# A change to a kernel

A Trainium2 kernel in raw Bass. Each change is traced through the code before it is run; then its result is given, and at the end why.

## The inputs

From the reference program:

~~~python
D_MODEL = 1024
BATCH = 1
SEQ = 256
DEPTH = 2
DEC_BATCH = 1
DEC_SEQ = 64
PAST_LEN = 512
CHUNK = 64
N_EVEN = (DEPTH + 1) // 2
N_ODD = DEPTH // 2
EPS = 1e-6
A_HEADS = 8
A_HEAD_DIM = 64
A_W = A_HEADS * A_HEAD_DIM
IDX_HEADS = 4
IDX_DIM = 64
TOPK_MAX = 256
Q_BLOCK = 64
N_BUCKETS = 32
MAX_DISTANCE = 128
B_HEADS = 4
B_KEY_DIM = 64
B_VAL_DIM = 128
B_KW = B_HEADS * B_KEY_DIM
B_VW = B_HEADS * B_VAL_DIM
B_GATE_RANK = 16
B_GATE_TAU = 16.0
C_HEADS = 8
C_HEAD_DIM = 128
C_W = C_HEADS * C_HEAD_DIM
CONV_WIDTH = 4
CONV_CH = 3 * C_W
D_FF = 2816
EVEN_SIZES = (A_W, A_W, A_W, IDX_HEADS * IDX_DIM, IDX_DIM, IDX_HEADS, B_KW, B_KW, B_VW, B_VW, B_GATE_RANK)
EVEN_IN = 3 * A_W + IDX_HEADS * IDX_DIM + IDX_DIM + IDX_HEADS + 2 * B_KW + 2 * B_VW + B_GATE_RANK
ODD_SIZES = (CONV_CH, C_W, C_HEADS, C_HEADS)
ODD_IN = CONV_CH + C_W + 2 * C_HEADS
kernel_name = 'streaming_dsa_gla_gdn_macaron_step'
~~~

The reference program's inputs, by name, type and shape:

~~~text
x_prompt: float32 [1, 256, 1024]
x_sample: float32 [1, 64, 1024]
cache_attn_k: float32 [1, 1, 512, 8, 64]
cache_attn_v: float32 [1, 1, 512, 8, 64]
cache_idx_k: float32 [1, 1, 512, 64]
state_gla: float32 [1, 1, 4, 64, 128]
state_delta: float32 [1, 1, 8, 128, 128]
state_conv: float32 [1, 1, 3, 3072]
ffn_norm: float32 [2, 2, 1024]
ffn_w_gate: float32 [2, 2, 1024, 2816]
ffn_w_up: float32 [2, 2, 1024, 2816]
ffn_w_down: float32 [2, 2, 2816, 1024]
mix_norm: float32 [2, 1024]
ev_w_in: float32 [1, 1024, 3412]
ev_q_norm: float32 [1, 64]
ev_k_norm: float32 [1, 64]
rel_bias: float32 [32, 8]
ev_gate_w2: float32 [1, 16, 256]
ev_gate_b2: float32 [1, 256]
ev_gla_norm: float32 [1, 128]
ev_w_out: float32 [1, 1024, 1024]
od_w_in: float32 [1, 1024, 4112]
od_conv_w: float32 [1, 4, 3072]
od_a_log: float32 [1, 8]
od_dt_bias: float32 [1, 8]
od_norm: float32 [1, 128]
od_w_out: float32 [1, 1024, 1024]
~~~

## The kernel

This version passes the check below. Parts that the changes do not touch are left out, as marked.

~~~python
from contextlib import ExitStack
import concourse.bass as bass
from concourse import mybir
ALU = mybir.AluOpType
ACT = mybir.ActivationFunctionType
F32 = mybir.dt.float32
F32R = mybir.dt.float32r
AX = mybir.AxisListType.X
P = 128
D = 1024
KT = D // P
TP, TS = 256, 64
# ... lines 13 to 19 left out
FT = FF // P
# ... lines 21 to 33 left out
N_BUCKETS, MAX_DIST = 32, 128
# ... lines 35 to 59 left out
def bucket_runs():
    def bucket(rel):
        n, half = abs(rel), N_BUCKETS // 2
        exact = half // 2
        if n >= exact:
            j = max(j for j in range(half - exact + 1) if n ** exact >= exact ** exact * (MAX_DIST // exact) ** j)
            n = min(half - 1, exact + j)
        return n + (half if rel > 0 else 0)
# ... lines 68 to 75 left out
def build(nc, I, O):
    with ExitStack() as ctx:
# ... lines 78 to 97 left out
        gu, _ = place("gu", 2, 2048)
# ... lines 99 to 111 left out
        w_parts = rounded("w_parts", RB_at + (KT + FT) * T, 2, 2, FT * P)
# ... lines 113 to 261 left out
        def head_rows(par):
            return slice(par * CH, (par + 1) * CH)
        def by_head(b):
            return bank(b)[:, 0:C_PAIRS * CH].rearrange("p (a t) -> p a t", a=C_PAIRS)
        def key_unit(u):
            return slice(u % NCH * CH, (u % NCH + 1) * CH)
# ... lines 268 to 309 left out
        gu_loaded = [sem("gu_loaded0"), sem("gu_loaded1")]
# ... lines 311 to 316 left out
        hi_done, lo_done, h_hi_done = sem("hi_done"), sem("lo_done"), sem("h_hi_done")
# ... lines 318 to 326 left out
        gains_in, y_out, x_in = sem("gains_in"), sem("y_out"), [sem("x_in0"), sem("x_in1"), sem("x_in2")]
        scratch = nc.dram_tensor("bias_rows", (A_H, REL_N), F32, kind="Internal").ap()
        def gu_source(n):
            slot = gu[:, n % 2, :]
            for f in range(4):
                if GU_FFN[f] <= n < GU_FFN[f] + FT:
                    g = n - GU_FFN[f]
                    return [(slot[:, j * 1024:(j + 1) * 1024].rearrange("p (k c) -> p k c", k=KT),
                             ffn_w(I[name], f)[:, :, g * P:(g + 1) * P])
                            for j, name in enumerate(("ffn_w_gate", "ffn_w_up"))]
            if GU_EV <= n < GU_EV + len(EV_LOADS):
                tiles = EV_LOADS[n - GU_EV]
                w = I["ev_w_in"][0].rearrange("(k p) c -> p k c", p=P)
                if tiles[1][0] == tiles[0][0] + P:
                    dst = slot.rearrange("p (k c) -> p k c", k=KT)
                    src = w[:, :, tiles[0][0]:tiles[0][0] + 256]
                    return [(dst[:, 4 * j:4 * j + 4, :], src[:, 4 * j:4 * j + 4, :]) for j in range(2)]
                return [(slot.rearrange("p (k c) -> p k c", k=KT)[:, :, 128 * j:128 * j + w_],
                         w[:, :, c0:c0 + w_]) for j, (c0, w_) in enumerate(tiles)]
            t = OD_TILES[2 * (n - GU_OD)]
            dst = slot.rearrange("p (k c) -> p k c", k=KT)
            src = I["od_w_in"][0].rearrange("(k p) c -> p k c", p=P)[:, :, t * P:t * P + 256]
            return [(dst[:, 4 * j:4 * j + 4, :], src[:, 4 * j:4 * j + 4, :]) for j in range(2)]
        def ffn_w(w, f):
            return w[f // 2, f % 2].rearrange("(k p) c -> p k c", p=P)
        def dn_source(n):
            for f in range(4):
                if DN_FFN[f] <= n < DN_FFN[f] + KT:
                    m = n - DN_FFN[f]
                    return (dn[:, n % 2, :].rearrange("p (k c) -> p k c", k=FT),
                            ffn_w(I["ffn_w_down"], f)[:, :, m * P:(m + 1) * P])
# ... lines 358 to 363 stand in the diff
            for f in range(4):
                if GU_FFN[f] <= n < GU_FFN[f] + FT:
                    return lo_done, halves_before(f, n - GU_FFN[f] + 1)
            return mix_lo, mix_halves(n) + 4
        def mix_halves(n):
            return 4 * (n - GU_EV) if n < GU_OD else 2 * N_EV + 4 * (n - GU_OD)
        def dn_free(n):
            for f in range(4):
                if DN_FFN[f] <= n < DN_FFN[f] + KT:
                    return lo_done, halves_before(f, FT + n - DN_FFN[f] + 1)
            if n < DN_EV + 4:
                return wo_lo, 2 * (n - DN_EV + 1)
            return wo_lo, 8 + 2 * (n - DN_OD + 1)
        X_FFN = [0, 16, 24, 40]
        X_EV, X_OD = 8, 32
        NORM_FFN = [0, 2, 3, 5]
        NORM_EV, NORM_OD = 1, 4
# ... lines 381 to 393 left out
        def _(sp):
            def load_gu(n):
                if n >= 2:
                    sp.wait_ge(*gu_free(n - 2))
                for dst, src in gu_source(n):
                    sp.dma_start(dst, src).then_inc(gu_loaded[n % 2], 16)
            def load_dn(n):
                if n >= 2:
                    sp.wait_ge(*dn_free(n - 2))
                dst, src = dn_source(n)
                sp.dma_start(dst, src).then_inc(dn_loaded[n % 2], 16)
            def load_caches():
                sp.dma_start(kcn, I["cache_attn_k"][0, 0].rearrange("(t p) h d -> p t (h d)", p=P)).then_inc(caches_in, 16)
                sp.dma_start(vcache, I["cache_attn_v"][0, 0].rearrange("(t p) h d -> p t (h d)", p=P)).then_inc(caches_in, 16)
                sp.dma_start(ipn, I["cache_idx_k"][0, 0].rearrange("(t p) d -> p t d", p=P)).then_inc(caches_in, 16)
                sp.dma_start(Sg5,
                             I["state_gla"][0, 0].rearrange("(a b) d e -> a (b d) e", b=2).rearrange("a q e -> q a e")).then_inc(caches_in, 16)
                sp.dma_start(w2[0:B_RANK, :], I["ev_gate_w2"][0]).then_inc(caches_in, 16)
            def ffn(f, following):
                wg, wu = ffn_w(I["ffn_w_gate"], f), ffn_w(I["ffn_w_up"], f)
                with sp.Fori(1, FT // 2) as i:
                    for slot in range(2):
                        sp.wait_ge(lo_done, halves_before(f, slot - 1) + 4 * i)
                        for j, w in enumerate((wg, wu)):
                            dst = gu[:, slot, j * 1024:(j + 1) * 1024].rearrange("p (k c) -> p k c", k=KT)
                            sp.dma_start(dst, w[:, :, bass.ds(256 * i + P * slot, P)]).then_inc(gu_loaded[slot], 16)
                load_dn(DN_FFN[f])
                load_dn(DN_FFN[f] + 1)
                if f == 0:
                    load_caches()
                if following is not None:
                    load_gu(following)
                    load_gu(following + 1)
                wd = ffn_w(I["ffn_w_down"], f)
                with sp.Fori(1, KT // 2) as i:
                    for slot in range(2):
                        sp.wait_ge(lo_done, halves_before(f, FT + slot - 1) + 4 * i)
                        sp.dma_start(dn[:, slot, :].rearrange("p (k c) -> p k c", k=FT),
                                     wd[:, :, bass.ds(256 * i + P * slot, P)]).then_inc(dn_loaded[slot], 16)
# ... lines 433 to 439 stand in the diff
            for l in range(2, len(EV_LOADS)):
                load_gu(GU_EV + l)
            load_gu(GU_FFN[1])
            load_gu(GU_FFN[1] + 1)
            sp.wait_ge(gu_done, GU_EV + len(EV_LOADS))
            load_dn(DN_EV)
            sp.wait_ge(s["k_ready"], 4)
            load_dn(DN_EV + 1)
            load_dn(DN_EV + 2)
            load_dn(DN_EV + 3)
            ffn(1, GU_FFN[2])
            sp.wait_ge(x_upd, X_FFN[1] + 2)
            sp.wait_ge(out_sem, 16 * 8)
            sp.dma_start(Sd[:, 1, :, :], I["state_delta"][0, 0].rearrange("h d e -> d h e")).then_inc(caches_in, 16)
            for at, c0, width in ((0, 4 * D, 16), (16, 4 * D, 16), (32, 4 * D + C_H, C_H)):
                sp.dma_start(wab[:, :, at:at + width],
                             I["od_w_in"][0].rearrange("(k p) c -> p k c", p=P)[:, :, c0:c0 + width]).then_inc(small_in, 16)
            ffn(2, GU_OD)
            for l in range(2, 16):
                load_gu(GU_OD + l)
            load_gu(GU_FFN[3])
            load_gu(GU_FFN[3] + 1)
            sp.wait_ge(gu_done, GU_OD + 16)
            load_dn(DN_OD)
            sp.wait_ge(o["t_pe"], 5 * NCH)
# ... lines 465 to 468 left out
            def store(dst, src):
                sp.dma_start(dst, src).then_inc(y_out, 16)
            y_rows = O["y_prompt"][0].rearrange("(i p) d -> p i d", p=P)
            for evacs, c0, c1 in ((11, 0, 512), (14, 512, 896)):
                sp.wait_ge(pro_evac, evacs)
                store(y_rows[:, :, c0:c1], ytok[:, :, c0:c1])
                store(O["y_sample"][0][:, c0:c1], ysample[0:TS, c0:c1])
            sp.wait_ge(pro_evac, 16)
            store(y_rows[:, :, 896:D], ytok[:, :, 896:D])
        @block.tensor
        def _(pe):
            mm, tr = pe.matmul, pe.transpose
            def prologue():
                pe.wait_ge(consts, 1)
                for i in range(3):
                    pe.wait_ge(x_in[i], 16)
                    rows = P if i < 2 else TS
                    for half in range(2):
                        for k in range(4):
                            ins = tr(bank(2 * i + half)[:, k * P:k * P + rows],
                                     xnat[0:rows, i, (4 * half + k) * P:(4 * half + k + 1) * P], ident[0:rows, 0:rows])
# ... lines 490 to 494 left out
                tr(bank(6)[:, 54:150], rs[0:96, P:2 * P], ident[0:96, 0:96])
                tr(bank(6)[:, 150:222], rs[0:72, 2 * P:3 * P], ident[0:72, 0:72]).then_inc(pro_pe, 1)
            def norm(r):
                if r == 0:
                    pe.wait_ge(pro_evac, 8)
                    pe.wait_ge(first_total, 1)
                    mm(bank(6, T), ones[:, :], squares[:, 0, :], start=True, stop=False)
                    mm(bank(6, T), ones[:, :], squares[:, 1, :], start=False, stop=True).then_inc(norm_sum, 1)
                    return
                pe.wait_ge(total_ready, r)
                mm(bank(6, T), ones[:, :], total, start=True, stop=True).then_inc(norm_sum, 1)
            def block_product(out, slot, at, hi, lo, first, last):
                w_hi, w_lo = w_parts[:, slot, 0, at:at + P], w_parts[:, slot, 1, at:at + P]
                mm(out, w_hi, hi, start=first, stop=False)
                mm(out, w_hi, lo, start=False, stop=False)
                return mm(out, w_lo, hi, start=False, stop=last)
            def ffn(f):
# ... lines 512 to 519 stand in the diff
                                                h_lo[:, k, :], k == 0, k == KT - 1)
                        ins.then_inc(done, 1)
                def down(slot, m, i):
                    pe.wait_ge(x_upd, X_FFN[f] + 1 + m + 2 * i)
                    for k in range(FT):
                        if k % (FT // 2) == 0:
                            pe.wait_ge(lo_done, halves_before(f, FT + m) + 1 + k // (FT // 2) + 4 * i)
                        if m == KT - 1 and k == FT // 2:
                            turn_out(1)
                        if type(i) is int and m == 0 and k in (0, FT - 1):
                            pe.wait_ge(act_split, FT * (f + 1) + 2 - (k == 0))
                        ins = block_product(bank(4 + slot, T), slot, k * P, act_hi[:, k * T:(k + 1) * T],
                                            act_lo[:, k * T:(k + 1) * T], k == 0, k == FT - 1)
                    ins.then_inc(dn_done, 1)
                gate_up(0, 0, 0)
                norm(NORM_FFN[f])
                gate_up(1, 1, 0)
                with pe.Fori(1, FT // 2) as i:
# ... lines 538 to 560 left out
            def project_out(base_dn, base_x, wo, lo_before, out_hi, out_lo, first):
                for m in range(KT):
# ... lines 563 to 567 left out
                    for i in range(KT):
                        k = (first + i) % KT
# ... lines 570 to 687 left out
            def weigh(b, out, rrow, done=None):
                for p in range(IDX_PAIRS):
                    ins = mm(out, dwi[:, 2 * b + p, :], rrow(p), start=(p == 0), stop=(p == 1))
                if done is not None:
                    ins.then_inc(done, 1)
# ... lines 693 to 722 left out
            def token_rows(name, banks_, src, done):
# ... lines 724 to 730 left out
            def gla_and_attention():
# ... lines 732 to 762 left out
                def gla_outputs(half):
# ... lines 764 to 766 left out
                    for u in range(5 * half, 5 * half + 5):
# ... lines 768 to 775 left out
                    if half:
# ... lines 777 to 810 left out
                def values(b):
# ... lines 812 to 818 left out
                    for p in range(A_PAIRS):
                        for kt in kts:
                            w = min(P, nk - kt * P)
                            for par in range(2):
                                head = slice(p * P + par * CH, p * P + (par + 1) * CH)
# ... lines 824 to 849 left out
                def values_sample(e):
# ... lines 851 to 854 left out
                    for kt in range(5):
                        for par in range(2):
                            head = slice(p * P + par * CH, p * P + (par + 1) * CH)
# ... lines 858 to 952 left out
            def gate_rows(half):
                if half == 0:
# ... lines 955 to 958 left out
                for h in range(4):
                    ins = mm(bank(4 + h, T), ident[0:C_H, 4 * half + h:4 * half + h + 1].to_broadcast([C_H, P]),
# ... lines 961 to 1066 left out
            def recurrence():
# ... lines 1068 to 1099 left out
                def state_change(n_, h):
# ... lines 1101 to 1104 left out
                    for pp in range(2):
                        p = 2 * h + pp
                        for par in range(2):
                            rows = slice(par * CH, (par + 1) * CH)
# ... lines 1109 to 1162 left out
        def _(sc):
# ... lines 1164 to 1169 left out
            def copy(out, in_, scale=1.0):
                return act_(out, in_, ACT.Copy, scale=scale)
            def prologue():
# ... lines 1173 to 1187 left out
                for i in range(3):
                    n_ = P if i < 2 else TS
                    sc.wait_ge(pro_pe, 2 * i + 1)
                    copy(xT[:, 0:4, i * P:i * P + n_], bank(2 * i).rearrange("p (k c) -> p k c", k=4)[:, :, 0:n_])\
                        .then_inc(pro_evac, 1)
                sc.wait_ge(pro_pe, 7)
                copy(cols[:, 0:32], bank(7, 32)).then_inc(pro_evac, 1)
            def other_params():
                sc.wait_ge(pro_pe, 8)
                copy(cols[:, 32:C_QN], bank(6, 222)[:, 32:C_QN])
                copy(cols[:, C_QN:C_QN + 1], bank(6, 222)[:, C_QN:C_QN + 1], A_D ** -0.5)
                copy(cols[:, C_KN:222], bank(6, 222)[:, C_KN:222]).then_inc(pro_evac, 1)
            def rsqrt(out, in_, scale, read=None):
                ins = act_(out, in_, ACT.Ln, scale=scale, bias=eps_col)
                if read is None:
                    link(ins)
                else:
                    sem_, count = read
                    ins.then_inc(sem_, 1)
                    sc.wait_ge(sem_, count)
# ... lines 1208 to 1212 left out
            def split_gate_up(f, slot, c, i, halves=(0, 1)):
                n = GU_FFN[f] + c
                sc.wait_ge(gu_loaded[slot], 32 * (n // 2) + 32 + 32 * i)
                if type(i) is not int or c >= 2:
                    sc.wait_ge(gu_done, n - 1 + 2 * i)
                elif f == 2:
                    sc.wait_ge(dn_done, DN_FFN[1] + KT - 1 + c)
                elif f:
                    if f == 1:
                        sc.wait_ge(s["pv_evac"], NCH)
                        sc.wait_ge(s["ob_ready"], 4)
                        sc.wait_ge(out_sem, 16 * 8)
                    else:
                        sc.wait_ge(o["og"], NCH)
                        sc.wait_ge(out_sem, 16 * 12)
                for j in halves:
                    copy(w_parts[:, slot, 0, j * 1024:(j + 1) * 1024], gu[:, slot, j * 1024:(j + 1) * 1024])\
                        .then_inc(hi_done, 1)
            def split_down(f, slot, m, i):
                n = DN_FFN[f] + m
                sc.wait_ge(dn_loaded[slot], 16 * (n // 2) + 16 + 16 * i)
                if type(i) is not int or m >= 2:
# ... lines 1235 to 1237 left out
                for j in range(2):
                    w = slice(j * FT * P // 2, (j + 1) * FT * P // 2)
                    copy(w_parts[:, slot, 0, w], dn[:, slot, w]).then_inc(hi_done, 1)
            def split_mix(n, t, halves=(0, 1)):
                j = t % 2
                sc.wait_ge(gu_loaded[n % 2], 32 * (n // 2 + 1))
                if t < 2:
                    sc.wait_ge(lo_done, halves_before(1 if n < GU_OD else 3, 0))
                raw = gu[:, n % 2, :].rearrange("p (k c) -> p k c", k=KT)[:, :, j * P:(j + 1) * P]
# ... lines 1247 to 1250 left out
                for half in halves:
                    if t >= 2 and not early and half == 0:
                        sc.wait_ge(mix_half, t + 1 - ago + (0 if n < GU_OD else N_EV))
                    elif t >= 2 and not early:
                        sc.wait_ge((gu_half, gu_done)[j], n + 1 - ago // 2)
                    copy(mix_parts(n, t)[:, 0, half * 512:(half + 1) * 512].rearrange("p (k c) -> p k c", k=4),
                         raw[:, 4 * half:4 * half + 4, :]).then_inc(mix_hi, 1)
            def open_stage(gain, x_base):
                for k in range(KT):
                    sc.wait_ge(x_upd, x_base - KT + k + 3)
                    copy(h_hi[:, k, :], xT[:, k, :], cols[:, gain + k:gain + k + 1]).then_inc(h_hi_done, 1)
            def ffn(f, gain, x_base):
                def tanh(slot, c, i):
                    sc.wait_ge(scaled, FT * f + 1 + c + 2 * i)
                    act_(tanh_g[:, slot, :], gated[:, slot, :], ACT.Tanh, scale=0.5).then_inc(tanh_done, 1)
                if f == 0:
                    sc.wait_ge(pro_evac, 7)
                if f in (0, 3):
                    sc.wait_ge(x_upd, x_base + 2)
# ... lines 1270 to 1276 stand in the diff
                    split_gate_up(0, 0, 0, 0, (1,))
                    other_params()
                    for j in range(4):
                        act_(squares[:, 2 * j:2 * j + 2, :], xT[:, 2 * j:2 * j + 2, :], ACT.Square).then_inc(sq_done, 1)
                split_gate_up(f, 1, 1, 0)
                root(NORM_FFN[f])
                tanh(0, 0, 0)
                with sc.Fori(0, FT // 2 - 1) as i:
                    split_gate_up(f, 0, 2, i)
                    tanh(1, 1, i)
                    split_gate_up(f, 1, 3, i)
                    tanh(0, 2, i)
                split_down(f, 0, 0, 0)
                tanh(1, FT - 1, 0)
                split_down(f, 1, 1, 0)
                with sc.Fori(1, KT // 2) as i:
                    split_down(f, 0, 0, i)
                    split_down(f, 1, 1, i)
                if f == 1:
                    split_gate_up(2, 0, 0, 0)
            def split_out(base_dn, m, wo):
# ... lines 1298 to 1301 left out
                for half in range(2):
                    w = slice(half * 1024, (half + 1) * 1024)
                    copy(wo[m % 2][0][:, w], dn[:, n % 2, w]).then_inc(wo_hi, 1)
            def even():
# ... lines 1306 to 1309 left out
                def cached_keys_out(p):
                    sc.wait_ge(s["kct_pe"], p + 1)
                    copy(kcT[:, p, :], bank(4 + p % 2)).then_inc(s["kct_evac"], 1)
                def cached_index_keys_out():
                    sc.wait_ge(s["kct_pe"], 5)
                    copy(kiT[0:IDX_D, TP:TP + PAST], bank(6)[0:IDX_D, :])
                    copy(kiT[IDX_D:P, TP:TP + PAST], bank(6)[0:IDX_D, :]).then_inc(s["kct_evac"], 1)
                for l, tiles in enumerate(EV_LOADS):
                    for j, done in ((0, gu_half), (1, gu_done)):
# ... lines 1319 to 1323 left out
                        sc.wait_ge(done, GU_EV + l + 1)
                        if T_VB <= t < T_VB + 4:
                            dst = vbx[:, (t - T_VB) // 2, :, (t % 2) * CH:(t % 2 + 1) * CH]
                            copy(dst, bank(t % 4, T).rearrange("p (c t) -> p c t", t=CH)).then_inc(s["ev_evac"], 1)
                        else:
                            copy(pr[0:w, t, :], bank(t % 4, T)[0:w, :]).then_inc(s["ev_evac"], 1)
# ... lines 1330 to 1369 left out
                def rows_out(name, dst, i, bk):
# ... lines 1371 to 1373 left out
                    copy(dst[0:n_, i, :], bank(bk)[0:n_, :], *scale).then_inc(s[name + "tok_evac"], 1)
# ... lines 1375 to 1394 left out
                def turned(b):
# ... lines 1396 to 1399 left out
                    for kt, bk in enumerate(turn_banks[b]):
                        w = min(P, nk - kt * P)
                        ins = copy(pT[0:w, pt_slot(b) + kt, :], bank(bk)[0:w, :])
# ... lines 1403 to 1408 left out
                def turned_sample(e):
# ... lines 1410 to 1412 left out
                    copy(pT[:, 0:4, p * P:(p + 1) * P], bank(sample_banks[e]).rearrange("p (k q) -> p k q", k=4))
                    copy(pT[0:TS, 4, p * P:(p + 1) * P], bank(3 + e % 2)[0:TS, 0:P]).then_inc(s["pt_evac"], 1)
                def heads_high(tiles, cols_, done):
                    sc.wait_ge(*done)
                    copy(ev_o_hi[:, tiles, cols_], oT[:, tiles, cols_]).then_inc(o_hi, 1)
# ... lines 1418 to 1424 left out
                copy(vp, PS[:, 0:1280].rearrange("p (u e) -> p u e", e=P)).then_inc(s["vk_evac"], 1)
                sc.wait_ge(s["kl_pe"], 1)
                copy(kl, PS[:, 1536:2176].rearrange("p (a t) -> p a t", a=B_PAIRS)).then_inc(s["vk_evac"], 1)
# ... lines 1428 to 1446 left out
                heads_high(slice(4, 8), slice(0, T), (s["ob_ready"], 4))
                heads_high(slice(0, 4), slice(0, TP), (s["pv_evac"], 4))
# ... lines 1449 to 1452 left out
                heads_high(slice(0, 4), slice(TP, T), (s["pv_evac"], 5))
                split_out(DN_EV, 1, ev_wo)
            def odd():
                def halo_tap(t):
                    sc.wait_ge(o["scaled"], t + 1)
                    raw, tile_ = padded(odd_bank(t)), OD_TILES[t]
                    copy(raw[:, 1:4, 1:HALO], raw[:, 0:3, CH + 1:CH + HALO])
                    copy(raw[:, 4, 1:HALO], cols[:, C_ST + tile_:C_ST + tile_ + 49:24])
                    at = C_CONV + 72 + tile_
                    copy(cring[:, t % 4, :].rearrange("p (c t) -> p c t", t=CH), raw[:, :, HALO:],
# ... lines 1463 to 1477 left out
                def row_exps(half):
                    sc.wait_ge(o["row_pe"], half + 1)
                    act_(expG[:, 4 * half:4 * half + 4, :], banks(4, 4, T), ACT.Exp).then_inc(o["eg"], 1)
# ... lines 1481 to 1493 left out
                def key_rows(c):
                    sc.wait_ge(o["kk_pe"], c + 1)
                    for p in range(C_PAIRS):
                        ins = copy(Kl[:, c, p, :], bank(6)[:, p * P:(p + 1) * P], klc[:, c, p:p + 1])
                    ins.then_inc(o["kt_evac"], 1)
                def first_u(c):
                    sc.wait_ge(o["u1_pe"], c + 1)
                    copy(uT[:, c, :, :], by_head(7 if c < 2 else 5)).then_inc(o["u1_evac"], 1)
                def y_out(m):
# ... lines 1503 to 1505 left out
                    copy(yT[:, m % 2, :, :], by_head(4)).then_inc(o["y_evac"], 1)
                def value_out(c):
# ... lines 1508 to 1510 left out
                    for p in range(C_PAIRS):
                        ins = copy(Vb[:, c, p, :], bank(value_bank(c))[:, p * P:(p + 1) * P], vcol[:, c, p:p + 1])
# ... lines 1513 to 1520 left out
                for t in range(N_OD):
# ... lines 1522 to 1548 left out
                    if 13 <= t < N_CONV:
                        y_out(t - 13)
# ... lines 1551 to 1554 left out
                    if t == 26:
                        sc.wait_ge(o["cs_pe"], 1)
                        copy(csr[0:72, :, :], bank(3)[0:72, 0:256].rearrange("p (a c) -> p a c", a=2)).then_inc(o["cs_evac"], 1)
                    if t >= N_CONV:
                        for m in (11 + 2 * (t - N_CONV), 12 + 2 * (t - N_CONV)):
                            if m < 25:
                                y_out(m)
# ... lines 1562 to 1569 left out
                def value_rows_out(n_, h):
# ... lines 1571 to 1573 left out
                    copy(vnew[:, 2 * h:2 * h + 2, :], bank(h)[:, 256:512].rearrange("p (a e) -> p a e", a=2))\
# ... lines 1575 to 1581 left out
                def output_unit(n_, h):
# ... lines 1583 to 1586 left out
                    for pp in range(2):
                        p = 2 * h + pp
                        ins = copy(unit[:, p, :], bank(4 + h)[:, pp * P:(pp + 1) * P], ocol[:, n_, p:p + 1])
                    ins.then_inc(o["o_evac"], 1)
                def output_high(n_, h):
                    w = slice(CHUNK_ORDER[n_] * CH, (CHUNK_ORDER[n_] + 1) * CH)
                    sc.wait_ge(o["og"], 2 * n_ + h + 1)
                    copy(od_o_hi[:, 4 * h:4 * h + 4, w], oT[:, 4 * h:4 * h + 4, w]).then_inc(o_hi, 1)
# ... lines 1595 to 1611 left out
            def epilogue():
                for part, c0, c1 in ((0, 0, 512), (1, 512, 896)):
                    for i in range(3):
                        sc.wait_ge(pro_pe, 8 + 3 * part + i + 1)
                        n_ = P if i < 2 else TS
                        copy((ytok[:, i, c0:c1] if i < 2 else ysample[0:TS, c0:c1]), bank(y_bank(part, i))[0:n_, 0:c1 - c0])\
                            .then_inc(pro_evac, 1)
                sc.wait_ge(pro_pe, 16)
                copy(ytok[:, :, 896:D], banks(0, 2, P)).then_inc(pro_evac, 1)
                sc.wait_ge(pro_evac, 16)
                sc.dma_start(O["y_sample"][0][:, 896:D], ysample[0:TS, 896:D]).then_inc(y_out, 16)
# ... lines 1623 to 1627 left out
            split_gate_up(1, 0, 0, 0)
# ... lines 1629 to 1637 left out
            split_gate_up(3, 0, 0, 0)
# ... lines 1639 to 1641 left out
        def _(ve):
            tt, ts, stt, cp = ve.tensor_tensor, ve.tensor_scalar, ve.scalar_tensor_tensor, ve.tensor_copy
# ... lines 1644 to 1650 left out
            def split_half(f, raw, slot, c, i, j):
                w = slice(j * raw.shape[2] // 2, (j + 1) * raw.shape[2] // 2)
                ve.wait_ge(hi_done, halves_before(f, c) + 1 + j + 4 * i)
                tt(w_parts[:, slot, 1, w], raw[:, slot, w], w_parts[:, slot, 0, w].bitcast(F32), ALU.subtract)\
                    .then_inc(lo_done, 1)
            def split(f, raw, slot, c, i):
                for j in range(2):
                    split_half(f, raw, slot, c, i, j)
            def low_parts(r, gain, tiles, h_lo=h_lo):
                for k in tiles:
                    ve.wait_ge(h_hi_done, KT * r + k + 1)
                    stt(h_lo[:, k, :], xT[:, k, :], cols[:, gain + k:gain + k + 1], h_hi[:, k, :].bitcast(F32),
                        ALU.mult, ALU.subtract).then_inc(h_ready, 1)
            def ffn(f, gain):
                act_hi_32 = act_hi[:, :].bitcast(F32)
                mids = (2 * FT + KT) * f
                def activate(slot, c, i):
# ... lines 1668 to 1670 left out
                    tt(gated[:, slot, :], bank(2 * slot, T), rstd, ALU.mult).then_inc(scaled, 1)
                    ve.wait_ge(tanh_done, n + 1)
                    stt(gated[:, slot, :], tanh_g[:, slot, :], 1.0, gated[:, slot, :], ALU.add, ALU.mult)\
                        .then_inc(act_mid, 1)
                    ve.wait_ge(act_mid, mids + 1 + 2 * c + 4 * i)
                    ve.wait_ge(gu_done, GU_FFN[f] + 1 + c + 2 * i)
                    tt(gated[:, slot, :], gated[:, slot, :], bank(2 * slot + 1, T), ALU.mult).then_inc(act_done, 1)
                    ve.wait_ge(act_done, n + 3)
                    cols_ = slice(c * T, (c + 1) * T) if type(i) is int else bass.ds(2 * T * i + T * c, T)
                    cp(act_hi[:, cols_], gated[:, slot, :]).then_inc(act_mid, 1)
                    ve.wait_ge(act_mid, mids + 2 + 2 * c + 4 * i)
                    tt(act_lo[:, cols_], gated[:, slot, :], act_hi_32[:, cols_], ALU.subtract).then_inc(act_split, 1)
                def residual(slot, m, i):
                    ve.wait_ge(dn_done, DN_FFN[f] + 1 + m + 2 * i)
                    tt(tanh_g[:, slot, :], bank(4 + slot, T), rstd, ALU.mult).then_inc(act_mid, 1)
                    ve.wait_ge(act_mid, mids + 2 * FT + 1 + m + 2 * i)
                    xm = xf[:, m * T:(m + 1) * T] if type(i) is int else xf[:, bass.ds(2 * T * i + T * m, T)]
                    stt(xm, tanh_g[:, slot, :], 0.25, xm, ALU.mult, ALU.add).then_inc(x_upd, 1)
# ... lines 1689 to 1695 stand in the diff
                        ve.wait_ge(sq_done, j + 1)
                        ins = tt(squares[:, 0:2, :], squares[:, 0:2, :], squares[:, 2 * j:2 * j + 2, :], ALU.add)
                        if j < 3:
                            link(ins)
                    ins.then_inc(first_total, 1)
                elif f == 3:
                    low_parts(NORM_FFN[f], gain, range(KT))
                split(f, gu, 1, 1, 0)
                wait_rstd(NORM_FFN[f])
                activate(0, 0, 0)
                with ve.Fori(0, FT // 2 - 1) as i:
                    split(f, gu, 0, 2, i)
                    activate(1, 1, i)
                    split(f, gu, 1, 3, i)
                    activate(0, 2, i)
                split(f, dn, 0, FT, 0)
                activate(1, FT - 1, 0)
                with ve.Fori(0, KT // 2 - 1) as i:
# ... lines 1714 to 1721 left out
                if f == 1:
                    split(2, gu, 0, 0, 0)
# ... lines 1724 to 1734 left out
            def open_odd():
                ve.memset(PS[:, 0:2048].rearrange("p (b w) -> p b w", w=512)[:, :, 1:HALO], 0.0)
                ve.wait_ge(small_in, 96)
                tt(wab, wab, cols[:, C_MIX + 8:C_MIX + 16].unsqueeze(2).to_broadcast([P, KT, 40]), ALU.mult)\
                    .then_inc(o["odd_open"], 1)
            def split_out(base_dn, m, wo, before, halves_=(0, 1)):
                for half in halves_:
                    w = slice(half * 1024, (half + 1) * 1024)
                    if before + 2 * m + half:
                        ve.wait_ge(wo_lo, before + 2 * m + half)
                    ve.wait_ge(wo_hi, before + 2 * m + half + 1)
                    tt(wo[m % 2][1][:, w], dn[:, (base_dn + m) % 2, w], wo[m % 2][0][:, w].bitcast(F32), ALU.subtract)\
                        .then_inc(wo_lo, 1)
            def residual(base_dn, wo, before):
                for m in range(KT):
                    if m in (2, 4):
                        split_out(base_dn, m // 2 + 1, wo, before)
                    if m == 6:
                        split(1 if base_dn == DN_EV else 3, gu, 0, 0, 0)
                    ve.wait_ge((dn_half, dn_done)[m % 2], half_count(base_dn, m))
                    tt(xT[:, m, :], bank(4 + m % 2, T), xT[:, m, :], ALU.add).then_inc(x_upd, 1)
# ... lines 1756 to 1763 left out
            def even():
                def scaled_tiles(*tiles):
                    for t in tiles:
# ... lines 1767 to 1769 left out
                        tt(pr[0:w, t, :], bank(t % 4, T)[0:w, :], by[0:w, :], ALU.mult).then_inc(s["ev_scaled"], 1)
# ... lines 1771 to 1775 left out
                for h in (slice(0, IDX_D), slice(IDX_D, P)):
                    cp(kiT[h, 0:TP], pr[0:IDX_D, T_KI, 0:TP])
                    cp(kiT[h, TP + PAST:TP + NK_S], pr[0:IDX_D, T_KI, TP:T])
                for par in range(2):
                    h = slice(par * IDX_D, (par + 1) * IDX_D)
# ... lines 1781 to 1791 left out
                for par in range(2):
                    h = slice(par * CH, (par + 1) * CH)
# ... lines 1794 to 1797 left out
                tt(dwi, istk.unsqueeze(1).to_broadcast([P, 10, CH]),
                   wcol.rearrange("p c a -> p (c a)").unsqueeze(2).to_broadcast([P, 10, CH]), ALU.mult)\
                    .then_inc(s["dwi_ready"], 1)
                tt(square, rstd, rstd, ALU.mult)
# ... lines 1802 to 1834 left out
                for p in range(A_PAIRS):
                    for par in range(2):
                        h = slice(par * A_D, (par + 1) * A_D)
# ... lines 1838 to 1854 left out
                link(stt(banks(6, 2, T), gx, 0.0, gx2, ALU.min, ALU.subtract))
                for p in range(B_PAIRS):
                    for c in range(NCH):
                        w = slice(c * CH, (c + 1) * CH)
# ... lines 1859 to 1861 left out
                tt(gdm.rearrange("p a (c t) -> p (a c) t", t=CH), g4, g4[:, :, CH // 2:CH // 2 + 1].to_broadcast([P, 10, CH]),
                   ALU.subtract)
                tt(gdl.rearrange("p a (c t) -> p (a c) t", t=CH), g4[:, :, CH - 1:CH].to_broadcast([P, 10, CH]), g4,
                   ALU.subtract).then_inc(s["g_args"], 1)
# ... lines 1866 to 1868 left out
                def gla_masked():
                    ve.wait_ge(s["ga_pe"], 1)
                    tt(km.rearrange("p a (c t) -> p (a c) t", t=CH), PS[:, 3072:3712].rearrange("p (u t) -> p u t", t=CH),
# ... lines 1872 to 1889 left out
                def gla_out():
                    ve.wait_ge(s["grstd"], 1)
                    tt(o_rows, PS[:, 0:1280].rearrange("p (u e) -> p u e", e=P), gcol.unsqueeze(2).to_broadcast([P, 10, P]),
# ... lines 1893 to 1901 left out
                def logits(b):
# ... lines 1903 to 1907 left out
                    if b:
                        ve.wait_ge(s["prepared"], (None, 3, 4, 6)[b])
                        ins = tt(L, raw_logit(b), L, ALU.add)
                    else:
                        ve.wait_ge(s["bias_in"], 32)
                        ins = tt(L, raw_logit(b), biasT[:, :, PAST:NK_S], ALU.add)
# ... lines 1914 to 1916 left out
                def logits_sample(e):
# ... lines 1918 to 1922 left out
                    tt(L[:, 0:512], bank(sample_banks[e]), biasT[:, p, 0:512], ALU.add)
                    tt(L[:, 512:NK_S], sample_tail(e), biasT[:, p, 512:NK_S], ALU.add).then_inc(s["l_done"], 1)
# ... lines 1925 to 1932 left out
                def probs(b):
# ... lines 1934 to 1936 left out
                    tt(logit(b), logit(b), mx[:, b, 0, :].unsqueeze(2).to_broadcast([P, A_PAIRS, nk]), ALU.mult)\
# ... lines 1938 to 1941 left out
                def heads_low(n_, tiles, cols_):
                    ve.wait_ge(o_hi, n_ + 1)
                    tt(ev_o_lo[:, tiles, cols_], oT[:, tiles, cols_], ev_o_hi[:, tiles, cols_].bitcast(F32),
                       ALU.subtract).then_inc(o_lo, 1)
# ... lines 1946 to 1977 left out
                heads_low(0, slice(4, 8), slice(0, T))
                heads_low(1, slice(0, 4), slice(0, TP))
                heads_out(4)
                heads_low(2, slice(0, 4), slice(TP, T))
                split_out(DN_EV, 1, ev_wo, 0)
                residual(DN_EV, ev_wo, 0)
            def odd():
# ... lines 1985 to 1987 left out
                def sums_by_pair(first):
                    return hcol[:, first:first + 2, :].rearrange("p g (a c) -> p c g a", a=2)
                def scale(t):
# ... lines 1991 to 1993 left out
                    if t < N_CONV:
                        tt(raw, raw, by_token, ALU.mult).then_inc(o["scaled"], 1)
                    else:
                        if t == N_CONV:
                            ve.wait_ge(o["qe"], NCH)
                        tt(zT[:, t - N_CONV, :].rearrange("p (c t) -> p c t", t=CH), raw, by_token, ALU.mult)\
# ... lines 2000 to 2021 left out
                def gates_scaled():
                    ve.wait_ge(o["ab_pe"], 1)
                    tt(g[0], bank(4, T)[0:C_H, :], rstd[0:C_H, :], ALU.mult)
                    tt(g[3], bank(4, T)[32:32 + C_H, :], rstd[32:32 + C_H, :], ALU.mult).then_inc(s["g_neg"], 1)
                def gate_sums():
                    ve.wait_ge(s["g_ln"], 2)
                    ve.wait_ge(o["masks"], 1)
                    link(tt(g[0], g[0], g[2], ALU.add))
# ... lines 2030 to 2039 left out
                def differences(half):
                    ve.wait_ge(o["eg"], half + 1)
                    ins = cp(gl[:, 4 * half:4 * half + 4, :],
                             banks(4, 4, T).rearrange("p h (c t) -> p h c t", t=CH)[:, :, :, CH - 1])
                    if half == 1:
                        link(ins)
                        for par in range(2):
                            h = slice(par * CH, (par + 1) * CH)
                            tt(klc[h, :, :], gl[h, par:8:2, :].rearrange("p a c -> p c a"), colG[h, 0, :, :], ALU.subtract)
                    pairs = slice(2 * half, 2 * half + 2)
                    for par in range(2):
                        h = head_rows(par)
                        ins = tt(Dm[h, :, pairs, :],
                                 banks(4, 4, T)[h, par:4:2, :].rearrange("p a (c t) -> p c a t", t=CH),
                                 colG[h, 0, :, pairs].unsqueeze(3).to_broadcast([CH, NCH, 2, CH]), ALU.subtract)
# ... lines 2055 to 2076 left out
                def first_t(c):
                    ve.wait_ge(o["lev0"], c + 1)
                    tt(tT[:, c, :, :], unit64.unsqueeze(1).to_broadcast([P, C_PAIRS, CH]), tT[:, c, :, :],
                       ALU.subtract).then_inc(o["t1"], 1)
# ... lines 2081 to 2084 left out
                def queries(c):
                    ve.wait_ge(o["kk_pe"], NCH + c + 1)
                    ve.wait_ge(o["am"], c + 1)
                    tt(At[:, c, :, :], by_head(5), At[:, c, :, :], ALU.mult)\
                        .then_inc(o["kk_used"], 1)
                    q = qv[:, :, c, :].rearrange("p b (a t) -> p b a t", a=2)
                    tt(q, q, expG[:, :, c * CH:(c + 1) * CH].rearrange("p (b a) t -> p b a t", a=2), ALU.mult)\
                        .then_inc(o["qe"], 1)
                def inverse_update(m):
# ... lines 2094 to 2096 left out
                    tt(matrix, matrix, by_head(6), ALU.subtract).then_inc(o["t_upd"], 1)
# ... lines 2098 to 2150 left out
                def state_next(n_, h):
                    c = CHUNK_ORDER[n_]
                    heads = slice(4 * h, 4 * h + 4)
# ... lines 2154 to 2157 left out
                    if n_:
                        ve.wait_ge(o["decayed"], 2 * n_ - 1 + h)
                        ins = tt(by_pair(state_after(c)), by_pair(S_decayed), change, ALU.add)
# ... lines 2161 to 2163 left out
                def output_norm(n_, h):
                    c = CHUNK_ORDER[n_]
                    pairs = slice(2 * h, 2 * h + 2)
# ... lines 2167 to 2169 left out
                def output_gate(n_, h):
                    w = slice(CHUNK_ORDER[n_] * CH, (CHUNK_ORDER[n_] + 1) * CH)
                    heads = slice(4 * h, 4 * h + 4)
# ... lines 2173 to 2175 left out
                def output_high(h):
                    w = slice(CHUNK_ORDER[NCH - 1] * CH, (CHUNK_ORDER[NCH - 1] + 1) * CH)
                    heads = slice(4 * h, 4 * h + 4)
# ... lines 2179 to 2181 left out
                def output_low(n_, h):
                    w = slice(CHUNK_ORDER[n_] * CH, (CHUNK_ORDER[n_] + 1) * CH)
                    heads = slice(4 * h, 4 * h + 4)
                    ve.wait_ge(o_hi, 3 + 2 * n_ + h + 1)
                    tt(od_o_lo[:, heads, w], oT[:, heads, w], od_o_hi[:, heads, w].bitcast(F32), ALU.subtract)\
# ... lines 2187 to 2230 left out
        def _(po):
# ... lines 2232 to 2250 left out
            for par in range(2):
                h = slice(par * CH, (par + 1) * CH)
# ... lines 2253 to 2258 left out
            for b, lo, hi in bucket_runs():
                ins = po.tensor_copy(biasrow[0:A_H, lo + REL0:hi + REL0 + 1],
                                     rbT[0:A_H, b:b + 1].to_broadcast([A_H, hi - lo + 1]))
# ... lines 2262 to 2267 left out
            def squares_of(r, x_base, before_last=None):
                for k in range(KT):
                    if k == KT - 1 and before_last is not None:
# ... lines 2271 to 2280 left out
            def split_mix(n, t):
                j = t % 2
                raw = gu[:, n % 2, :].rearrange("p (k c) -> p k c", k=KT)[:, :, j * P:(j + 1) * P]
                for half in range(2):
                    w = slice(half * 512, (half + 1) * 512)
                    po.wait_ge(mix_hi, mix_halves(n) + 2 * j + half + 1)
                    po.tensor_tensor(mix_parts(n, t)[:, 1, w].rearrange("p (k c) -> p k c", k=4),
                                     raw[:, 4 * half:4 * half + 4, :],
                                     mix_parts(n, t)[:, 0, w].bitcast(F32).rearrange("p (k c) -> p k c", k=4),
                                     ALU.subtract).then_inc(mix_lo, 1)
            def split_out(base_dn, m, wo, before):
                for half in range(2):
                    w = slice(half * 1024, (half + 1) * 1024)
                    po.wait_ge(wo_hi, before + 2 * m + half + 1)
                    po.tensor_tensor(wo[m % 2][1][:, w], dn[:, (base_dn + m) % 2, w], wo[m % 2][0][:, w].bitcast(F32),
                                     ALU.subtract).then_inc(wo_lo, 1)
# ... lines 2297 to 2369 left out
            def masked(dst, src, mask, done):
                po.tensor_tensor(dst, src, mask.to_broadcast([P, C_PAIRS, CH]), ALU.mult).then_inc(done, 1)
# ... lines 2372 to 2393 left out
            def decay(n_, h):
                c = CHUNK_ORDER[n_]
                heads = slice(4 * h, 4 * h + 4)
                if n_ == 1:
                    po.wait_ge(caches_in, 16 * 6)
                    po.wait_ge(o["sum"], 4)
                else:
                    po.wait_ge(o["s_upd"], 2 * n_ - 1 + h)
                po.tensor_tensor(S_decayed[:, heads, :], state_before(c)[:, heads, :],
                                 es8[:, heads, c:c + 1].to_broadcast([P, 4, P]), ALU.mult).then_inc(o["decayed"], 1)
            for n_ in range(1, NCH):
                decay(n_, 0)
                decay(n_, 1)
                if n_ == 2:
                    split_out(DN_OD, 0, od_wo, 8)
                if n_ == 3:
                    split_out(DN_OD, 1, od_wo, 8)
            po.wait_ge(o["s_upd"], 2 * NCH)
            store(O["p_delta"][0, 0].rearrange("h d e -> d h e"), Sd[:, 0, :, :])
            store(O["s_delta"][0, 0].rearrange("h d e -> d h e"), S_sample)
            squares_of(NORM_FFN[3], X_FFN[3])
            po.wait_ge(out_sem, 16 * 12)
            po.wait_ge(y_out, 16 * 6)
INPUTS = ["x_prompt", "x_sample", "cache_attn_k", "cache_attn_v", "cache_idx_k", "state_gla", "state_delta",
          "state_conv", "ffn_norm", "ffn_w_gate", "ffn_w_up", "ffn_w_down", "mix_norm", "ev_w_in", "ev_q_norm",
          "ev_k_norm", "rel_bias", "ev_gate_w2", "ev_gate_b2", "ev_gla_norm", "ev_w_out", "od_w_in", "od_conv_w",
          "od_a_log", "od_dt_bias", "od_norm", "od_w_out"]
OUTPUTS = [("y_prompt", (1, TP, D)), ("y_sample", (1, TS, D)),
           ("p_attn_k", (1, 1, TP, 8, 64)), ("p_attn_v", (1, 1, TP, 8, 64)), ("p_idx_k", (1, 1, TP, 64)),
           ("p_gla", (1, 1, 4, 64, 128)), ("p_delta", (1, 1, 8, 128, 128)), ("p_conv", (1, 1, 3, 3072)),
           ("s_attn_k", (1, 1, TS, 8, 64)), ("s_attn_v", (1, 1, TS, 8, 64)), ("s_idx_k", (1, 1, TS, 64)),
           ("s_gla", (1, 1, 4, 64, 128)), ("s_delta", (1, 1, 8, 128, 128)), ("s_conv", (1, 1, 3, 3072))]
def kernel(**inputs):
    import numpy as np
    import concourse.bacc as bacc
    from concourse.bass_utils import run_bass_kernel_spmd
    nc = bacc.Bacc("TRN2", target_bir_lowering=False, num_devices=1)
    arrays = {f"in_{name}": np.ascontiguousarray(inputs[name]) for name in INPUTS}
    ins = {name: nc.dram_tensor(f"in_{name}", arrays[f"in_{name}"].shape, F32, kind="ExternalInput").ap()
           for name in INPUTS}
    outs = {name: nc.dram_tensor(f"out_{name}", shape, F32, kind="ExternalOutput").ap() for name, shape in OUTPUTS}
    build(nc, ins, outs)
    r = run_bass_kernel_spmd(nc, [arrays], core_ids=[0])
    return tuple(r.results[0][f"out_{name}"] for name, _ in OUTPUTS)
~~~

## The check

Each version is built for the chip and then run in the instruction-level simulator with its race detector on. The run must end, and the outputs must be finite and agree with the reference within bounds. A version can fail by a data race, a semaphore race, a deadlock, NaN or inf, wrong values, a read of memory that it has not written, or a refusal by the build. The simulator fills memory that was never written with NaN and refuses most reads of bytes that still belong to an earlier tile.

## Change 1, to the kernel above

~~~diff
--- before.py
+++ after.py
@@ -358,6 +358,7 @@
             w, m = (I["ev_w_out"], n - DN_EV) if n < DN_EV + 4 else (I["od_w_out"], n - DN_OD)
             return (dn[:, n % 2, 0:2048].rearrange("p (k c) -> p k c", k=KT),
                     w[0].rearrange("(k p) c -> p k c", p=P)[:, :, m * 256:(m + 1) * 256])
+        first_hi, first_lo, first_weights = x_in
         def halves_before(f, c):
             return 2 * ((FT + KT) * f + c)
         def gu_free(n):
@@ -433,7 +434,10 @@
             for i in range(2):
                 sp.dma_start(xnat[:, i, :], I["x_prompt"][0, i * P:(i + 1) * P, :]).then_inc(x_in[i], 16)
             sp.dma_start(xnat[0:TS, 2, :], I["x_sample"][0]).then_inc(x_in[2], 16)
-            load_gu(0)
+            (gate_dst, gate_src), (up_dst, up_src) = gu_source(0)
+            for half, done in ((slice(0, 4), first_weights), (slice(4, KT), gu_loaded[0])):
+                sp.dma_start(gate_dst[:, half, :], gate_src[:, half, :]).then_inc(done, 16)
+            sp.dma_start(up_dst, up_src).then_inc(gu_loaded[0], 16)
             sp.wait_ge(params_in, 16 * 10)
             load_gu(1)
             ffn(0, GU_EV)
@@ -512,8 +516,14 @@
                 def gate_up(slot, c, i):
                     pe.wait_ge(act_done, FT * f + 1 + c + 2 * i)
                     for j, done in ((0, gu_half), (1, gu_done)):
-                        pe.wait_ge(lo_done, halves_before(f, c) + 1 + j + 4 * i)
+                        first = f == 0 and type(i) is int and c == 0 and j == 0
+                        if not first:
+                            pe.wait_ge(lo_done, halves_before(f, c) + 1 + j + 4 * i)
                         for k in range(KT):
+                            if first and k == 0:
+                                pe.wait_ge(first_lo, 17)
+                            if first and k == 4:
+                                pe.wait_ge(lo_done, 1)
                             if type(i) is int and c == 0 and j == 0:
                                 pe.wait_ge(h_ready, KT * NORM_FFN[f] + k + 1)
                             ins = block_product(bank(2 * slot + j, T), slot, j * 1024 + k * P, h_hi[:, k, :],
@@ -1270,7 +1280,10 @@
                     for k in range(KT):
                         copy(h_hi[:, k, :], xT[:, k, :], cols[:, gain + k:gain + k + 1]).then_inc(h_hi_done, 1)
                         if f == 0 and k == 1:
-                            split_gate_up(0, 0, 0, 0, (0,))
+                            sc.wait_ge(first_weights, 32)
+                            copy(w_parts[:, 0, 0, 0:512], gu[:, 0, 0:512]).then_inc(first_hi, 1)
+                            sc.wait_ge(gu_loaded[0], 32)
+                            copy(w_parts[:, 0, 0, 512:1024], gu[:, 0, 512:1024]).then_inc(hi_done, 1)
                 else:
                     open_stage(gain, x_base)
                 if f == 0:
@@ -1689,7 +1702,9 @@
                 xf = xT[:, :, :].rearrange("p k t -> p (k t)")
                 if f == 0:
                     low_parts(0, gain, range(2))
-                    split_half(0, gu, 0, 0, 0, 0)
+                    for w, hi, count, lo in ((slice(0, 512), first_hi, 17, first_lo), (slice(512, 1024), hi_done, 1, lo_done)):
+                        ve.wait_ge(hi, count)
+                        tt(w_parts[:, 0, 1, w], gu[:, 0, w], w_parts[:, 0, 0, w].bitcast(F32), ALU.subtract).then_inc(lo, 1)
                     low_parts(0, gain, range(2, KT))
                     split_half(0, gu, 0, 0, 0, 1)
                     for j in range(1, 4):
~~~

### Trace

1. Hunks in order.
 - Aliases: `first_hi, first_lo, first_weights = x_in`, so `first_hi` is x_in0, `first_lo` is x_in1 and `first_weights` is x_in2.
 - SP: `load_gu(0)` becomes three DMAs. Gate k 0..3 increments `first_weights`. Gate k 4..7 and the up matrix increment `gu_loaded[0]`.
 - PE `gate_up`: for f=0, c=0, j=0 with an integer i, the `lo_done` wait is replaced by `first_lo` 17 at k=0 and `lo_done` 1 at k=4.
 - ACT: the gate half is copied in two 512-column pieces. The first waits `first_weights` 32 and increments `first_hi`. The second waits `gu_loaded[0]` 32 and increments `hi_done`.
 - DVE: two 512-column subtractions, the first from `first_hi` 17 to `first_lo`, the second from `hi_done` 1 to `lo_done`.

2. DMA shapes. `gu_source(0)` has GU_FFN[0] <= 0, so g = 0 and it returns two pairs. `gate_dst` is `slot[:, 0:1024]` viewed as p, 8, 128. `gate_dst[:, 0:4, :]` covers columns 0..511 and `gate_dst[:, 4:8, :]` covers 512..1023. The source is sliced on the same k, giving [128, 4, 128] on both sides. The up pair fills columns 1024..2047. All 2048 columns of slot 0 are written, with dim 0 as the partition.

3. Does the count on `gu_loaded[0]` still fit? Formerly two DMAs gave 32. Now gate-high and up give 16 + 16 = 32. ACT waits 32 before the second piece, and `split_gate_up(0, 0, 0, 0, (1,))` waits 32*0 + 32 = 32. The next load of slot 0, in the Fori at i=1, adds 32 more and the wait there is 64. Neither 32 can be reached by one of the first two DMAs alone, and refills are held behind `sp.wait_ge(lo_done, halves_before(f, slot - 1) + 4 * i)`. The count is unchanged.

4. `hi_done` and `lo_done` totals. The old gate half gave one increment of each, and the new code gives one of each from the second piece. DVE waits `hi_done` 1 for it, then `split_half(0, gu, 0, 0, 0, 1)` waits 0 + 1 + 1 = 2. Later formulas see the same totals.

5. Operands of the pieces. ACT copies `gu[:, 0, 0:512]` into `w_parts[:, 0, 0, 0:512]`, and DVE writes `w_parts[:, 0, 1, 0:512]`. Both are SBUF with matching widths. In PE, `at` is k*128: k=0..3 reads columns 0..511 and k=4..7 reads 512..1023. At k=0 `first_lo` 17 needs the DVE increment, which follows its `first_hi` 17 wait, so the high piece is finished too. At k=4 `lo_done` 1 needs the second subtraction, which waited on `hi_done` 1. No unwritten weights are read.

6. Deadlock? ACT performs h_hi k=0,1 before both pieces. DVE performs `low_parts(0, gain, range(2))`, which needs those two, then the pieces, then tiles 2..7. ACT's copies wait only on SP's loads, and SP issues all three before `params_in`. PE at k=0 and 1 waits on `h_ready` and `first_lo`; from k=2 it needs later `h_ready` values, which DVE issues after its pieces. There is no cycle.

7. Can reuse of x_in0 disturb `pe.wait_ge(x_in[0], 16)`? Its increments are 16 from the prompt DMA and 1 from ACT. The ACT increment follows the transposed x in xT, since `sc.wait_ge(pro_evac, 7)` precedes the opening, and those evacuations follow `pro_pe` from PE's transposes, issued after its waits. The +1 cannot help meet 16. The 17 requires the whole DMA plus the one increment.

8. x_in1 is the same with DVE as the late incrementer: its subtraction follows `h_hi_done` and `first_hi`, both after the prologue. PE's 16 is met by the DMA only, and its later 17 needs both.

9. x_in2: who adds the 16 that PE's prologue waits for? SP issues `sp.dma_start(xnat[0:TS, 2, :], I["x_sample"][0]).then_inc(x_in[2], 16)` and directly afterwards the gate k 0..3 DMA with `.then_inc(done, 16)` where done is `first_weights`, the same semaphore. No SP wait stands between them. Both add 16, and PE's loop for i=2 does `pe.wait_ge(x_in[i], 16)`.

10. Could queue order make the first 16 belong to x_sample? The Trainium skill (DMA page) states that completion is not FIFO per issuing engine, that the engines of one DMA finish independently, and that two DMAs in flight sharing one semaphore can satisfy a lower wait with a mixture of increments. Example: x_sample has posted 10 increments and the weights DMA 6. The semaphore reads 16, PE passes, and `tr(...)` reads `xnat[0:64, 2, ...]` while some sample rows have not landed. The HWDGE rule also lets the sequencer post 16 − k at once if fewer engines are used.

11. Does another wait close it? PE's earlier waits in that loop are on x_in0 and x_in1, filled by other DMAs. `consts` is not tied by any printed line to the sample load. ACT's `sc.wait_ge(first_weights, 32)` is sound as a total, but comes after PE's transposes and does not protect the 16. Prologue lines 490 to 494 are left out, but they follow the first transposes.

12. Values if the sample DMA happens to finish first: correct, since everything after it is ordered. The fault is therefore in the ordering of the semaphore, not in arithmetic. The possible early read of xnat is its consequence.

13. Weighing: shapes, totals, piece coverage and the 17-counts hold. The one fault is x_in2, where a wait for 16 can be met by increments of either of two unordered DMAs. This is met in PE's prologue, before any new compute runs. The forecast is that the race detector reports this as a semaphore race, with a data race on xnat as the less likely first label.

Verdict before the run: it fails with a semaphore race (chance of passing: 10 in 100).

### Result

The version failed with a semaphore race.

~~~text
SemaphoreRace: PE (I-493) waits for semaphore $144 x_in2 >= 16, which can be met by SP (I-85) (incremented it to 16) and also by SP (I-86) (incremented it to 32): on hardware the wait may pass after either.
~~~

## Trying a fix

Step 9 found it: in the message, PE's x_in2 >= 16 can be met by I-85, the x_sample load, or I-86, the gate k 0..3 load through first_weights. That load needs its own semaphore and ACT a count of 16.

~~~diff
--- before.py
+++ after.py
@@ -359,5 +359,5 @@
             return (dn[:, n % 2, 0:2048].rearrange("p (k c) -> p k c", k=KT),
                     w[0].rearrange("(k p) c -> p k c", p=P)[:, :, m * 256:(m + 1) * 256])
-        first_hi, first_lo, first_weights = x_in
+        first_hi, first_lo, first_weights = x_in[0], x_in[1], sem("first_weights")
         def halves_before(f, c):
             return 2 * ((FT + KT) * f + c)
@@ -1281,5 +1281,5 @@
                         copy(h_hi[:, k, :], xT[:, k, :], cols[:, gain + k:gain + k + 1]).then_inc(h_hi_done, 1)
                         if f == 0 and k == 1:
-                            sc.wait_ge(first_weights, 32)
+                            sc.wait_ge(first_weights, 16)
                             copy(w_parts[:, 0, 0, 0:512], gu[:, 0, 0:512]).then_inc(first_hi, 1)
                             sc.wait_ge(gu_loaded[0], 32)
~~~

Only the x_sample load now raises x_in2, so PE's 16 has one meaning, and one DMA meets ACT's 16 on first_weights. The aliases on x_in0 and x_in1 stay: their +1 follows PE's prologue waits. The new risks are one more semaphore, whose helper is left out, and a second fault hidden behind the early stop. Both look small. Chance of passing: 87 in 100.

The patched version passed the check.

The pass confirms for the check that x_in2, raised only by the `x_sample` load, gives PE's wait one meaning; it was not run on a chip. The patch cures the fault and adds no wait. It gives up only the reuse of x_in2, at the price of one more semaphore. That the +1 on x_in0 and x_in1 follows PE's waits rests partly on left-out prologue lines; no other printed place needs mending.

## Why change 1 failed

The rule comes from the message and from the Trainium skill's DMA page: DMAs issued by one engine need not complete in order, and two in flight on one semaphore can let a wait pass early. Before the change the wait was safe because the `x_sample` load was the semaphore's one printed incrementer.

By the same page a chip could transpose sample rows that have not landed (not run).

The trace in hindsight. The forecast was right. Step 9 decided it by finding both 16s on one semaphore with no wait between them, and step 10 gave the mechanism with a valid mixture, 10 + 6 = 16. Steps 7 and 8 rest partly on left-out prologue lines, since not every increment behind `pro_evac` 7 is printed. The result agrees with them: the patched version keeps the +1 reuse of `x_in[0]` and `x_in[1]` with the 17 waits. It also keeps the 512-column pieces and the `gu_loaded[0]` count of 32, so the questions of steps 2 to 6 are settled for the check.

To carry over. When a change reuses a semaphore under a new name, list every wait on the old name and check that no new increment can stand in for one that the wait was written for. Either the new increment is ordered after the wait, or after the increments that the wait counts, or the wait is raised to the total that includes it, or the new increment goes to a semaphore of its own, with the count of its wait lowered to match. Issue order on the same engine does not order the increments of two DMAs.
